# A change to a kernel

A Trainium2 kernel in Tile. Each change is traced through the code before it is run; then its result is given, and at the end why.

## The inputs

From the reference program:

~~~python
D_MODEL = 1024
BATCH = 1
SEQ = 1024
DEPTH = 1
DEC_BATCH = 1
DEC_SEQ = 512
PAST_LEN = 128
MIX_WIDTH = D_MODEL
MLA_HEADS = 8
QK_NOPE = 64
QK_ROPE = 32
V_HEAD = 64
MLA_WIDTH = MLA_HEADS * V_HEAD
Q_LORA = 256
KV_LORA = 256
FNET_GROUPS = 4
FNET_WIDTH = MIX_WIDTH - MLA_WIDTH
FNET_GROUP_DIM = FNET_WIDTH // FNET_GROUPS
IN_COLS = Q_LORA + KV_LORA + QK_ROPE + FNET_WIDTH
D_FF = 2816
CONV_W = 3
ROPE_THETA = 10000.0
RMS_EPS = 1e-6
Q_BLOCK = 128
ATTN_SCALE = 1.0 / math.sqrt(QK_NOPE + QK_ROPE)
kernel_name = "hybrid_mla_fnet_convffn_encoder"
_drawn_inputs = setup_inputs
def setup_inputs(seed: int = 0) -> dict:
    key = jax.random.key(seed)
    ks = jax.random.split(key, 20)
    f32 = jnp.float32
    def nrm(k, shape, fan_in):
        return jax.random.normal(k, shape, f32) * (fan_in ** -0.5)
    def gain(k, dim):
        return 1.0 + 0.02 * jax.random.normal(k, (DEPTH, dim), f32)
    return {
        "x_prompt": jax.random.normal(ks[0], (BATCH, SEQ, D_MODEL), f32),
        "x_sample": jax.random.normal(ks[1], (DEC_BATCH, DEC_SEQ, D_MODEL), f32),
        "g_pre_mix": gain(ks[2], D_MODEL),
        "w_in": nrm(ks[3], (DEPTH, D_MODEL, IN_COLS), D_MODEL),
        "g_q": gain(ks[4], Q_LORA),
        "w_uq": nrm(ks[5], (DEPTH, Q_LORA, MLA_HEADS * (QK_NOPE + QK_ROPE)), Q_LORA),
        "g_kv": gain(ks[6], KV_LORA),
        "w_ukv": nrm(ks[7], (DEPTH, KV_LORA, MLA_HEADS * (QK_NOPE + V_HEAD)), KV_LORA),
        "w_fnet": nrm(ks[8], (DEPTH, FNET_GROUPS, FNET_GROUP_DIM, FNET_GROUP_DIM), FNET_GROUP_DIM),
        "w_out": nrm(ks[9], (DEPTH, MIX_WIDTH, D_MODEL), MIX_WIDTH),
        "g_post_mix": gain(ks[10], D_MODEL),
        "g_pre_ffn": gain(ks[11], D_MODEL),
        "w_gate": nrm(ks[12], (DEPTH, D_MODEL, D_FF), D_MODEL),
        "w_up": nrm(ks[13], (DEPTH, D_MODEL, D_FF), D_MODEL),
        "conv_w": nrm(ks[14], (DEPTH, CONV_W, D_FF), CONV_W),
        "conv_b": 0.01 * jax.random.normal(ks[15], (DEPTH, D_FF), f32),
        "w_down": nrm(ks[16], (DEPTH, D_FF, D_MODEL), D_FF),
        "g_post_ffn": gain(ks[17], D_MODEL),
    }
def setup_inputs(seed=0):
    import zlib
    import numpy as np
    out = dict(_drawn_inputs(seed))
    spreads = {}
    factors = {'g_pre_mix': 3.33,
     'g_q': 8.0,
     'g_kv': 8.0,
     'g_post_mix': 3.536,
     'g_pre_ffn': 3.388,
     'conv_b': 22.834,
     'g_post_ffn': 17.762}
    for name, (base, spread) in spreads.items():
        noise = np.random.default_rng([zlib.crc32(name.encode()), seed]).standard_normal(out[name].shape)
        drawn = base * np.exp(spread * noise) if base else spread * noise
        out[name] = __import__('jax').numpy.asarray(drawn.astype(out[name].dtype))
    for name, factor in factors.items():
        out[name] = (out[name] * factor).astype(out[name].dtype)
    return out
~~~

## The kernel

This version passes the check below. Parts that the changes do not touch are left out, as marked.

~~~python
import math
from contextlib import ExitStack
import concourse.bass as bass
import concourse.tile as tile
from concourse import mybir
from concourse.masks import make_identity
from concourse._compat import with_exitstack
F32 = mybir.dt.float32
F32R = mybir.dt.float32r
AF = mybir.ActivationFunctionType
ALU = mybir.AluOpType
AX = mybir.AxisListType
PSUM = bass.MemoryType.PSUM
DRAM = bass.MemoryType.DRAM
P = 128
D = 1024
KT = D // P
S_LONG = 1024
S_SHORT = 512
HEADS = 8
NOPE = 64
ROPE = 32
LORA = 256
GROUPS = 4
D_FF = 2816
NJ = D_FF // P
EPS = 1e-6
ORDER = (7, 0, 1, 2, 3, 4, 5, 6)
ATTN_SCALE = 1.0 / math.sqrt(NOPE + ROPE)
NPG = 51
# ... lines 31 to 42 left out
):
    nc = tc.nc
    w_in, w_uq, w_ukv, w_fnet, w_out = w_in[0], w_uq[0], w_ukv[0], w_fnet[0], w_out[0]
    w_gate, w_up, conv_w, w_down = w_gate[0], w_up[0], conv_w[0], w_down[0]
    sb = ctx.enter_context(tc.tile_pool(name="sb", bufs=1))
    psp = ctx.enter_context(tc.tile_pool(name="psp", bufs=1, space=PSUM))
    dr = ctx.enter_context(tc.tile_pool(name="dr", bufs=1, space=DRAM))
    uid = [0]
    def nm(base):
        uid[0] += 1
        return f"{base}_{uid[0]}"
    def pg(shape, dt, base):
        return sb.tile(shape, dt, tag="pg", bufs=NPG, name=nm(base))
    def small(base, n=1, bufs=8):
        return sb.tile([P, n], F32, tag=f"sm_{base}", bufs=bufs, name=nm(base))
    def ps1(base):
        return psp.tile([P, 512], F32, tag="ps", bufs=4, name=nm(base))
    def ps2(base):
        return psp.tile([P, 1024], F32, tag="ps2", bufs=2, name=nm(base))
    def f32(ap):
        return ap.bitcast(F32)
    mm = nc.tensor.matmul
    def load(dst, src):
        nc.sync.dma_start(dst, src)
    def store(dst, src):
        nc.sync.dma_start(dst, src)
    pending = [[], []]
    def store_later(dst, src):
        pending[1].append((dst, src))
    def flush(keep=0):
        pending[0] += pending[1][:0 if keep else len(pending[1])]
        for dst, src in pending[0]:
            store(dst, src)
        pending[:] = [pending[1] if keep else [], []]
    def split(hi, lo, src, lo_eng=None):
        nc.scalar.copy(hi, src)
        (lo_eng or nc.gpsimd).tensor_tensor(out=lo, in0=src, in1=f32(hi), op=ALU.subtract)
    ident = sb.tile([P, P], F32, name="ident")
    make_identity(nc, ident)
    sel = sb.tile([P, P], F32, name="sel")
    mhalf = sb.tile([P, 2], F32, name="mhalf")
    nc.vector.memset(mhalf, -0.5)
    mone = sb.tile([P, 1], F32, name="mone")
    nc.vector.memset(mone, -1.0)
    par = sb.tile([P, P], F32, name="par")
    first_row = {}
    def load_params(col, entries):
        rows = pg([P, P], F32, "parr")
        row = 0
        for keys, ap, n in entries:
            load(rows[row:row + n, :], ap.rearrange("(k p) -> k p", p=P))
            step = n // len(keys)
            for i, key in enumerate(keys):
                first_row[key] = col + row + i * step
            row += n
        return col, row, rows
    def finish_params(col, row, rows):
        pt0 = ps1("pt0")
        nc.tensor.transpose(pt0[:, 0:row], rows[0:row, :], ident[0:row, 0:row])
        nc.vector.tensor_copy(par[:, col:col + row], pt0[:, 0:row])
    def param(key, i):
        c = first_row[key] + i
        return par[:, c:c + 1]
    def rstd(ss, n, cols=1):
        v = small("v", cols)
        nc.vector.tensor_scalar(out=v, in0=ss, scalar1=1.0 / n, scalar2=EPS, op0=ALU.mult, op1=ALU.add)
        r = small("r", cols)
        nc.gpsimd.tensor_tensor(out=r, in0=v, in1=mhalf[:, 0:cols], op=ALU.pow)
        return r
    def transposed_split(blocks, col, gcol, base):
        pt = ps1(base)
        for b in range(4):
            nc.tensor.transpose(pt[:, b * P:(b + 1) * P], blocks[b][:, col:col + P], ident)
        t = pg([P, 2, 512], F32R, base)
        nc.scalar.activation(t[:, 0, :], pt, AF.Copy, scale=gcol)
        nc.vector.scalar_tensor_tensor(out=t[:, 1, :], in0=pt, scalar=gcol, in1=f32(t[:, 0, :]), op0=ALU.mult, op1=ALU.subtract)
        return t
    def seq(x, y, S, tdft, name):
# ... lines 121 to 124 left out
        q.mixT = dr.tile([D, S], F32, name=f"mixT_{name}")
        q.x1 = dr.tile([S, D], F32, name=f"x1_{name}")
# ... lines 127 to 132 left out
    def load_x(q, c, blocks=range(4)):
        xs = []
        for b in blocks:
            t0 = c * 512 + b * P
            xb = pg([P, D], F32, "xb")
            load(xb, q.x[t0:t0 + P, :])
            xs.append(xb)
        return xs
    def norm_x(xs):
        for xb in xs:
            junk = pg([P, D], F32, "junk")
            ss = small("ss")
            nc.scalar.activation(junk, xb, AF.Square, accum_out=ss)
            r = rstd(ss, D)
            nc.vector.tensor_scalar(out=xb, in0=xb, scalar1=r, scalar2=None, op0=ALU.mult)
    def prep_win(w, k, raw, eng):
        hi = pg([P, 1024], F32R, "winh")
        lo = pg([P, 1024], F32R, "winl")
        split(hi, lo, raw, eng)
        w.t.append((hi, lo))
    def load_win(k):
        raw = pg([P, 1024], F32, "winr")
        load(raw[:, 0:512], w_in[k * P:(k + 1) * P, 0:512])
        load(raw[:, 512:1024], w_in[k * P:(k + 1) * P, 544:1056])
        return raw
    def prep_win_kr(w):
        krr = pg([P, KT, 32], F32, "krr")
        load(krr, w_in[:, 512:544].rearrange("(k p) c -> p k c", p=P))
        w.kr = pg([P, KT, P], F32R, "krw")
        nc.scalar.copy(w.kr[:, :, 0:32], krr)
        nc.gpsimd.tensor_tensor(out=w.kr[:, :, 64:96], in0=krr, in1=f32(w.kr[:, :, 0:32]), op=ALU.subtract)
        for o in (0, 64):
            nc.gpsimd.tensor_copy(w.kr[:, :, o + 32:o + 48], f32(w.kr[:, :, o + 16:o + 32]))
            nc.gpsimd.tensor_copy(w.kr[:, :, o + 48:o + 64], f32(w.kr[:, :, o:o + 16]))
    def transpose_blocks(xs, k, bs, t):
        pt = ps1("hT")
        n = len(bs) * P
        for i, b in enumerate(bs):
            nc.tensor.transpose(pt[:, i * P:(i + 1) * P], xs[b][:, k * P:(k + 1) * P], ident)
        s, g = slice(bs[0] * P, bs[0] * P + n), param("pre", k)
        nc.scalar.activation(t[:, 0, s], pt[:, 0:n], AF.Copy, scale=g)
        nc.vector.scalar_tensor_tensor(out=t[:, 1, s], in0=pt[:, 0:n], scalar=g, in1=f32(t[:, 0, s]), op0=ALU.mult, op1=ALU.subtract)
    def transpose_x1(xs, k):
        return transposed_split(xs, k * P, param("pre", k), "hT")
    def in_products(w, hT, bs, outs, ks=range(KT)):
        for k in ks:
            wh, wl = w.t[k]
            for b, o in zip(bs, outs):
                s = slice(b * P, (b + 1) * P)
                for part, ww in ((0, wh), (0, wl), (1, wh)):
                    for i in range(2):
                        mm(o[i], hT[k][:, part, s], ww[:, i * 512:(i + 1) * 512],
                           start=(k == 0 and part == 0 and ww is wh), stop=(k == KT - 1 and part == 1))
    def pair_out(wide):
        if wide:
            t = ps2("pc")
            return t[:, 0:512], t[:, 512:1024]
        return ps1("pc"), ps1("pf")
    def in_finish(q, c, b, o, cb):
# ... lines 192 to 196 left out
        for i in range(2):
            hs = slice(i * LORA, (i + 1) * LORA)
            nc.scalar.activation(cn[:, hs], pc[:, hs], AF.Square, accum_out=ss[:, i:i + 1])
        r = rstd(ss, LORA, 2)
        for i in range(2):
            hs = slice(i * LORA, (i + 1) * LORA)
            nc.vector.tensor_scalar(out=cn[:, hs], in0=pc[:, hs], scalar1=r[:, i:i + 1], scalar2=None, op0=ALU.mult)
        cb.append(cn)
        tb = c * 4 + b
        half = q.KB // 2
# ... lines 207 to 219 left out
    def key_rope(q, c, w, hT, cs4):
        pk = ps1("pk")
        for k in range(KT):
            mm(pk, w.kr[:, k, :], hT[k][:, 0, :], start=(k == 0), stop=False)
            mm(pk, w.kr[:, k, :], hT[k][:, 1, :], start=False, stop=(k == KT - 1))
        km = pg([P, 512], F32, "km")
        nc.vector.tensor_tensor(out=km, in0=pk, in1=cs4[:, c * 512:(c + 1) * 512], op=ALU.mult)
        return km
    def key_rope_finish(q, c, km):
        if q.kr is None:
            q.kr = pg([P, q.S], F32, "kr")
        pk2 = ps1("pk2")
        mm(pk2, sel, km, start=True, stop=True)
        nc.scalar.copy(q.kr[:, c * 512:(c + 1) * 512], pk2)
    def transpose_c(q, c, cb):
        for t in range(4):
            q.c[t][c] = transposed_split(cb, t * P, param("q", t) if t < 2 else param("kv", t - 2), "cT")
    def prep_fourier():
        w = Ctx()
        tb = pg([P, 2, P], F32, "dft")
        load(tb, t_dft.rearrange("t p c -> p t c"))
        wf = pg([P, GROUPS, P], F32, "wf")
        load(wf, w_fnet.rearrange("g p c -> p g c"))
        raw = pg([P, 2, GROUPS * P], F32, "abr")
        for i in range(2):
# ... lines 245 to 247 left out
        w.hi = pg([P, 2, GROUPS * P], F32R, "abh")
        w.lo = pg([P, 2, GROUPS * P], F32R, "abl")
        split(w.hi, w.lo, raw)
        return w
    def fourier_load(q, n):
        raw = pg([P, 2, q.tdft.shape[3]], F32, "tr")
        load(raw, q.tdft[n])
        q.traw[n] = raw
    def fourier_table(q, n, eng=None):
        w = q.tdft.shape[3]
        if 4 * w <= 1024:
            t = pg([P, 2, 2, w], F32R, "th")
            th, tl = t[:, 0], t[:, 1]
        else:
            th = pg([P, 2, w], F32R, "th")
            tl = pg([P, 2, w], F32R, "tl")
        split(th, tl, q.traw[n], eng)
        q.tab[n] = (th, tl)
    def fourier_operand(q, key):
        eh = pg([P, 2, 512], F32R, "eh")
        el = pg([P, 2, 512], F32R, "el")
        split(eh, el, q.fold[key], nc.vector)
        q.ops[key] = (eh, el)
    def fourier_fold(q):
        a, b = q.fold["s", 0], q.fold["s", 1]
        for key, op in (("e", ALU.add), ("o", ALU.subtract)):
            t = q.fold[key] = pg([P, 2, 512], F32, "ff")
            nc.gpsimd.tensor_tensor(out=t, in0=a, in1=b, op=op)
    def fourier_positions(q, g):
        H, Q = q.S // 2, q.S // 4
# ... lines 278 to 280 left out
        py = [ps1("py"), ps1("py")]
        def products(i, cols, terms, first, last):
            o = py[i][:, cols]
            for z, (key, j, n, m, tc) in enumerate(terms):
                (eh, el), (th, tl) = q.ops[key], q.tab[n]
                a = first and z == 0
                mm(o, eh[:, j, gs], th[:, m, tc], start=a, stop=False)
                mm(o, eh[:, j, gs], tl[:, m, tc], start=False, stop=False)
                mm(o, el[:, j, gs], th[:, m, tc], start=False, stop=(last and z == len(terms) - 1))
        full = slice(0, H)
        if q.C == 1:
# ... lines 292 to 299 left out
        for i in range(2):
            src, dh, dl = py[i][:, full], yh[:, :, i, :], yl[:, :, i, :]
            if q.C == 2 and i == 0:
                src = src.rearrange("p (c t j) -> p c t j", c=2, t=2)
                dh, dl = (t.rearrange("p t (j c) -> p c t j", c=2) for t in (dh, dl))
            else:
                src = src.rearrange("p (t j) -> p t j", t=2)
            nc.scalar.copy(dh, src)
            nc.vector.tensor_tensor(out=dl, in0=src, in1=f32(dh), op=ALU.subtract)
        return yh, yl
    def fourier_channels(q, g, w, y):
        S, H, Q = q.S, q.S // 2, q.S // 4
        norm = 1.0 / math.sqrt(S * P)
        gs = slice(g * P, (g + 1) * P)
        yh, yl = y
        yh2, yl2 = (t.rearrange("p t i j -> p t (i j)") for t in y)
        def product(o, i, yhi, ylo):
            mm(o, w.hi[:, i, gs], yhi, start=True, stop=False)
            mm(o, w.hi[:, i, gs], ylo, start=False, stop=False)
            mm(o, w.lo[:, i, gs], yhi, start=False, stop=True)
        pv = ps1("pv")
        product(pv[:, 0:H], 1, yh2[:, 1, :], yl2[:, 1, :])
        pu = ps1("pu")
        product(pu[:, 0:H], 0, yh2[:, 0, :], yl2[:, 0, :])
        px = ps1("px")
        product(px[:, 0:2], 0, yh2[:, 1, 0:2], yl2[:, 1, 0:2])
        vs = pg([P, H], F32, "vs")
        nc.scalar.mul(vs, pv[:, 0:H], norm)
        nc.vector.memset(vs[:, 0:1], 0.0)
        fT = pg([P, S], F32, "fT")
        def stt(o, a, b, op):
            nc.vector.scalar_tensor_tensor(out=o, in0=a, scalar=norm, in1=b, op0=ALU.mult, op1=op)
        stt(fT[:, 0:H:2], pu[:, 0:Q], vs[:, 0:Q], ALU.subtract)
        stt(fT[:, 1:H:2], pu[:, Q:H], vs[:, Q:H], ALU.subtract)
        stt(fT[:, S - 2:H:-2], pu[:, 1:Q], vs[:, 1:Q], ALU.add)
        stt(fT[:, S - 1:H:-2], pu[:, Q:H], vs[:, Q:H], ALU.add)
        nc.scalar.mul(fT[:, H:H + 1], px[:, 0:1], norm)
        store(q.mixT[512 + g * P:512 + (g + 1) * P, :], fT)
    def fourier_steps(q, w):
        y = [None] * GROUPS
        def positions(g):
            y[g] = fourier_positions(q, g)
        def channels(g):
            fourier_channels(q, g, w, y[g])
        steps = [lambda: positions(0)]
        for g in range(GROUPS):
            if g + 1 < GROUPS:
                steps.append(lambda g=g: positions(g + 1))
            steps.append(lambda g=g: channels(g))
        return steps
    def load_attention(ws, w, cols):
        for kt in range(2):
            raw = pg([P, HEADS, cols], F32, "wqkvr")
            load(raw, w[kt * P:(kt + 1) * P, :].rearrange("p (h c) -> p h c", h=HEADS))
            ws.append(raw)
    def prep_attention_kv(w, wkv):
        w.q, w.k, w.v = [], [], []
        for kt in range(2):
            raw = wkv[kt]
            t = pg([P, 2, HEADS, 64], F32R, "wv")
            split(t[:, 0], t[:, 1], raw[:, :, 64:128], nc.vector)
            w.v.append(t.rearrange("p t h c -> p t (h c)"))
            t = pg([P, 2, HEADS, 64], F32R, "wk")
            for d0, s0, n in ((0, ORDER[0], 1), (1, 0, HEADS - 1)):
                split(t[:, 0, d0:d0 + n], t[:, 1, d0:d0 + n], raw[:, s0:s0 + n, 0:64])
            w.k.append(t.rearrange("p t h c -> p t (h c)"))
    def prep_attention_q(w, wq):
        for kt in range(2):
            raw = wq[kt]
            arr = pg([P, HEADS, P], F32, "wqa")
            for odd in range(2):
                src = raw[:, odd::2, :]
                dst = arr[:, odd::2, :]
                n0, r0 = (0, 64) if odd else (64, 0)
                nc.vector.tensor_copy(dst[:, :, n0:n0 + 64], src[:, :, 0:64])
                nc.vector.tensor_copy(dst[:, :, r0:r0 + 32], src[:, :, 64:96])
                nc.vector.tensor_copy(dst[:, :, r0 + 32:r0 + 48], src[:, :, 80:96])
                nc.vector.tensor_copy(dst[:, :, r0 + 48:r0 + 64], src[:, :, 64:80])
            hi = pg([P, HEADS, P], F32R, "wqh")
            lo = pg([P, HEADS, P], F32R, "wql")
            split(hi, lo, arr)
            w.q.append((hi, lo))
        w.cs = []
        for i in range(2):
            t = pg([P, S_LONG], F32, "cs")
            load(t, t_rope[i])
            w.cs.append(t)
    def attention_values(q, w, blocks=None):
        for b in blocks or range(q.KB):
            c, s = b // 4, slice((b % 4) * P, (b % 4 + 1) * P)
            pv = ps1("pv")
            for kt in range(2):
                ct = q.c[2 + kt][c]
                mm(pv, ct[:, 0, s], w.v[kt][:, 0, :], start=(kt == 0), stop=False)
                mm(pv, ct[:, 0, s], w.v[kt][:, 1, :], start=False, stop=False)
                mm(pv, ct[:, 1, s], w.v[kt][:, 0, :], start=False, stop=(kt == 1))
            t = pg([P, 4, 4, 64], F32R, "vc")
            src = pv.rearrange("p (a b c) -> p a b c", a=4, b=2)
            nc.scalar.copy(t[:, :, 0:4:3, :], src)
            nc.vector.tensor_tensor(out=t[:, :, 1:3, :], in0=src, in1=f32(t[:, :, 0:4:3, :]), op=ALU.subtract)
            q.vc[b] = t.rearrange("p a b c -> p a (b c)")
    def attention_keys(q):
        S, C = q.S, q.C
        for odd in range(2):
            rows = slice(64, P) if odd else slice(0, 64)
            if C == 1:
                t = pg([P, 2, S], F32R, "kt")
                hi, lo = t[:, 0, :], t[:, 1, :]
            else:
                hi, lo = pg([P, S], F32R, "kt"), pg([P, S], F32R, "kt")
            nc.scalar.copy(hi[rows, :], q.kr[rows, :])
            nc.vector.tensor_tensor(out=lo[rows, :], in0=q.kr[rows, :], in1=f32(hi[rows, :]), op=ALU.subtract)
            q.ks.append((hi, lo))
    def project_k(q, w, i):
        for c in range(q.C):
            pk = ps1("pk")
            s0 = i * P
            for kt in range(2):
                ct = q.c[2 + kt][c]
                mm(pk, w.k[kt][:, 0, s0:s0 + P], ct[:, 0, :], start=(kt == 0), stop=False)
                mm(pk, w.k[kt][:, 0, s0:s0 + P], ct[:, 1, :], start=False, stop=False)
                mm(pk, w.k[kt][:, 1, s0:s0 + P], ct[:, 0, :], start=False, stop=(kt == 1))
            cc = slice(c * 512, (c + 1) * 512)
            for odd in (1, 0):
                rows = slice(0, 64) if odd else slice(64, P)
                hi, lo = q.ks[odd]
                nc.scalar.copy(hi[rows, cc], pk[rows, :])
                nc.vector.tensor_tensor(out=lo[rows, cc], in0=pk[rows, :], in1=f32(hi[rows, cc]), op=ALU.subtract)
    def project_q(q, w, h):
        S = q.S
        if q.C == 1:
            t = pg([P, 2, S], F32R, "qh")
            hi, lo = t[:, 0, :], t[:, 1, :]
        else:
            hi, lo = pg([P, S], F32R, "qh"), pg([P, S], F32R, "ql")
        for c in range(q.C):
            pq = ps1("pq")
            for kt in range(2):
                ct = q.c[kt][c]
                wh, wl = w.q[kt]
                mm(pq, wh[:, h, :], ct[:, 0, :], start=(kt == 0), stop=False)
                mm(pq, wh[:, h, :], ct[:, 1, :], start=False, stop=False)
                mm(pq, wl[:, h, :], ct[:, 0, :], start=False, stop=(kt == 1))
            cc = slice(c * 512, (c + 1) * 512)
            t = pg([P, 512], F32, "qt")
            nc.vector.tensor_tensor(out=t, in0=pq, in1=w.cs[h % 2][:, cc], op=ALU.mult)
            split(hi[:, cc], lo[:, cc], t, nc.vector if q.C == 1 else None)
        q.qt[h] = (hi, lo)
    def scores(q, h, c, b, pr):
        S = q.S
# ... lines 450 to 464 left out
    def transpose_p(q, prs, kb):
        pt = ps1("pt")
        for b in range(4):
            nc.tensor.transpose(pt[:, b * P:(b + 1) * P], prs[b][:, kb * P:(kb + 1) * P], ident)
        t = pg([P, 2, 512], F32R, "pT")
        nc.scalar.copy(t[:, 0, :], pt)
        nc.vector.tensor_tensor(out=t[:, 1, :], in0=pt, in1=f32(t[:, 0, :]), op=ALU.subtract)
        return t
    def values(q, h, kb, t, pa):
        st = q.vc[kb][:, h // 2, (h % 2) * P:(h % 2 + 1) * P]
        mm(pa, st, t[:, 0, :], start=(kb == 0), stop=False)
        mm(pa, st, t[:, 1, :], start=False, stop=(kb == q.KB - 1))
    def attention_finish(q, h, c, pa):
        rows, other = (slice(64, P), slice(0, 64)) if h % 2 else (slice(0, 64), slice(64, P))
        t = pg([P, 512], F32, "at")
        nc.scalar.copy(t[rows, :], pa[other, :])
        nc.vector.tensor_tensor(out=t[rows, :], in0=pa[rows, :], in1=t[rows, :], op=ALU.add)
        store(q.mixT[h * 64:(h + 1) * 64, c * 512:(c + 1) * 512], t[rows, :])
    def attention(seqs, w, late, hooks):
        units = [(q, h, c) for q in seqs for h in ORDER for c in range(q.C)]
        LAG = 4
        queue = []
        prev = None
        def weigh():
            q, h, c, kb, t, pa = queue.pop(0)
            values(q, h, kb, t, pa)
            if kb == q.KB - 1:
                attention_finish(q, h, c, pa)
        for i in range(len(units) + 1):
# ... lines 494 to 501 left out
            for b in range(4):
                if cur is not None:
# ... lines 504 to 512 left out
                    scores(q, h, c, b, pr)
                    prs.append(pr)
                    if after is not None and after[2] == 0:
                        if b == 0:
                            project_q(after[0], w, after[1])
                        if b == 3 and after[1] % 2 == 1 and after[1] != ORDER[0]:
                            project_k(after[0], w, (after[1] + 1) // 2)
                        if b == 3 and after[1] == ORDER[0]:
                            attention_keys(after[0])
                            project_k(after[0], w, 0)
                if prev is not None:
                    q, h, c, ps = prev
                    per = q.KB // 4
                    for kb in range(b * per, (b + 1) * per):
                        t = transpose_p(q, ps, kb)
                        if pa is None:
                            pa = ps1("pa")
                        queue.append((q, h, c, kb, t, pa))
                        if len(queue) > LAG:
                            weigh()
                if cur is None and b == 0:
                    rest()
            prev = (*cur, prs) if cur is not None else None
        while queue:
            weigh()
    def load_wout(k):
        raw = pg([P, D], F32, "wor")
        load(raw, w_out[k * P:(k + 1) * P, :])
        return raw
    def prep_wout(raw, eng=None):
        hi = pg([P, D], F32R, "woh")
        lo = pg([P, D], F32R, "wol")
        split(hi, lo, raw, eng)
        return hi, lo
    def broadcast_gain(g):
        t = pg([P, D], F32, "gb")
        load(t, g.to_broadcast([P, D]))
        return t
    def mix_load(q, c):
        raws = []
        for k in range(0, KT, 2):
            raw = pg([P, 2, 512], F32, "mtr")
            load(raw, q.mixT[k * P:(k + 2) * P, c * 512:(c + 1) * 512].rearrange("(k p) s -> p k s", p=P))
            raws.append(raw)
        return raws
    def mix_operands(raws):
        mt = []
        for k, raw in enumerate(raws):
            hi = pg([P, 2, 512], F32R, "mth")
            lo = pg([P, 2, 512], F32R, "mtl")
            split(hi, lo, raw, nc.vector if k % 2 else nc.gpsimd)
            mt += [(hi[:, 0], lo[:, 0]), (hi[:, 1], lo[:, 1])]
        return mt
    HALVES = (slice(0, 512), slice(512, 1024))
    def out_product(b, mt, w):
        s = slice(b * P, (b + 1) * P)
        pm = ps2("pm")
        for k in range(KT):
            ah, al = mt[k]
            wh, wl = w[k]
            for st, mv in ((ah, wh), (ah, wl), (al, wh)):
                for hs in HALVES:
                    mm(pm[:, hs], st[:, s], mv[:, hs], start=(k == 0 and st is ah and mv is wh), stop=(k == KT - 1 and st is al))
        return pm
    def out_finish(q, c, b, pm, gb):
        t0 = c * 512 + b * P
        xb = pg([P, D], F32, "xb")
        load(xb, q.x[t0:t0 + P, :])
        m = pg([P, D], F32, "m")
        ss = small("ss")
        nc.scalar.activation(m, pm, AF.Square, accum_out=ss)
        r = rstd(ss, D)
        nc.vector.scalar_tensor_tensor(out=m, in0=pm, scalar=r, in1=gb, op0=ALU.mult, op1=ALU.mult)
        nc.vector.tensor_tensor(out=xb, in0=xb, in1=m, op=ALU.add)
        store(q.x1[t0:t0 + P, :], xb)
        ss = small("ss")
        nc.scalar.activation(m, xb, AF.Square, accum_out=ss)
        r = rstd(ss, D)
        nc.vector.tensor_scalar(out=m, in0=xb, scalar1=r, scalar2=None, op0=ALU.mult)
        return m
    def out_block(q, c, b, mt, w, gb):
        return out_finish(q, c, b, out_product(b, mt, w), gb)
    def transpose_h2(q, c, hb):
        for k in range(KT):
            q.h2[k][c] = transposed_split(hb, k * P, param("ffn", k), "h2T")
    def tt(eng, o, a, b, op):
        eng.tensor_tensor(out=o, in0=a, in1=b, op=op)
    def combine_left(a11, a12, a21, a22, base, eng):
        s12, s34 = pg([P, 2, 512], F32, base), pg([P, 2, 512], F32, base)
        n = a11.shape[1]
        s = [t[:, i, 0:n] for t in (s12, s34) for i in range(2)]
        tt(eng, s[0], a21, a22, ALU.add)
        tt(eng, s[1], s[0], a11, ALU.subtract)
        tt(eng, s[2], a11, a21, ALU.subtract)
        tt(eng, s[3], a12, s[1], ALU.subtract)
        return s12, s34
    def combine_right(b11, b12, b21, b22, base, eng, eng2=None):
        t12, t34 = pg([P, 2, 512], F32, base), pg([P, 2, 512], F32, base)
        tt(eng, t12[:, 0, :], b12, b11, ALU.subtract)
        tt(eng, t12[:, 1, :], b22, t12[:, 0, :], ALU.subtract)
        tt(eng2 or eng, t34[:, 0, :], b22, b12, ALU.subtract)
        tt(eng2 or eng, t34[:, 1, :], b21, t12[:, 1, :], ALU.subtract)
        return t12, t34
    def operand(src, base, eng):
        t = pg([P, 2, 512], F32R, base)
        split(t[:, 0, :], t[:, 1, :], src, eng)
        return t
    NPAIR = NJ // 2
    A11, A12, A22, S1, S2, S3, S4 = range(7)
    left = [dr.tile([7, P, 768], F32, name=f"left_{p}") for p in range(NPAIR)]
    def load_weight(w, j):
        raw = pg([P, KT, P], F32, "wr")
        load(raw, w[:, j * P:(j + 1) * P].rearrange("(k p) c -> p k c", p=P))
        return raw
    def convolve(g, t, j, S):
        nc.scalar.activation(t, g, AF.Identity, scale=param("w1", j), bias=param("cb", j))
        nc.vector.scalar_tensor_tensor(out=t[:, 1:S], in0=g[:, 0:S - 1], scalar=param("w0", j), in1=t[:, 1:S], op0=ALU.mult, op1=ALU.add)
        nc.vector.scalar_tensor_tensor(out=t[:, 0:S - 1], in0=g[:, 1:S], scalar=param("w2", j), in1=t[:, 0:S - 1], op0=ALU.mult, op1=ALU.add)
        nc.scalar.activation(t, t, AF.Gelu_apprx_tanh)
    class ShortGateUp:
        AHEAD = 3
        def __init__(self, q):
            self.q = q
            self.order = [(kind, j) for j in range(NJ) for kind in "gu"]
            self.done = 0
            self.ready = {}
            self.pair = None
        def prepare(self, upto):
            while self.done < min(upto, len(self.order)):
                kind, j = key = self.order[self.done]
                raw = load_weight(w_gate if kind == "g" else w_up, j)
                hi = pg([P, KT, P], F32R, "wh")
                lo = pg([P, KT, P], F32R, "wl")
                split(hi, lo, raw, nc.vector if kind == "u" else nc.gpsimd)
                self.ready[key] = (hi, lo)
                self.done += 1
        def product(self, kind, j, o):
            self.prepare(self.order.index((kind, j)) + 1 + self.AHEAD)
            hi, lo = self.ready.pop((kind, j))
            for k in range(KT):
                for st, part in ((hi, 0), (hi, 1), (lo, 0)):
                    mm(o, st[:, k, :], self.q.h2[k][0][:, part, :], start=(k == 0 and st is hi and part == 0), stop=(k == KT - 1 and st is lo))
            return o
        def unit(self, j):
            S = self.q.S
# ... lines 658 to 665 left out
            if j % 2:
                p, H, ta = j // 2, S // 2, self.pair
                s = combine_left(ta[:, 0, 0:H], ta[:, 1, 0:H], ta[:, 0, H:S], ta[:, 1, H:S], "sa", nc.vector)
                o = left[p].rearrange("i p c -> p i c")[:, :, 512:768]
                store_later(o[:, A11:A12 + 1, :], ta[:, :, 0:H])
# ... lines 671 to 673 left out
    class LongGateUp:
        def __init__(self, q):
            self.q = q
            self.a = [[None] * 4 for _ in range(7)]
            self.raw, self.w = {}, {}
            self.t = None
        def left(self, kk, hb):
            a = []
            for c in range(2):
                t = pg([P, 2, 512], F32, "ha")
                for i in range(2):
# ... lines 685 to 690 left out
                    else:
                        nc.scalar.activation(t[:, i, :], pt, AF.Copy, scale=param("ffn", k))
                a.append(t)
            s12, s34 = combine_left(a[0][:, 0, :], a[0][:, 1, :], a[1][:, 0, :], a[1][:, 1, :], "hs", nc.vector)
            self.parts = ((A11, a[0][:, 0, :]), (A12, a[0][:, 1, :]), (A22, a[1][:, 1, :]),
                          (S1, s12[:, 0, :]), (S2, s12[:, 1, :]), (S3, s34[:, 0, :]), (S4, s34[:, 1, :]))
        def left_operands(self, kk, n):
            for i, src in self.parts[n]:
                self.a[i][kk] = operand(src, "hl", nc.vector if i % 2 else nc.gpsimd)
        def fetch(self, j):
            if j < NJ and j not in self.raw:
                self.raw[j] = load_weight(w_gate, j), load_weight(w_up, j)
        def weight_steps(self, j):
# ... lines 704 to 710 left out
            def step(n):
                if n == "b11":
                    box["t"] = combine_right(b11, b12, b21, b22, "wt", nc.gpsimd)
                t12, t34 = box["t"]
                src = dict(b11=b11, t2=t12[:, 1, :], b21=b21, t1=t12[:, 0, :], t3=t34[:, 0, :], t4=t34[:, 1, :], b22=b22)[n]
                w[n] = operand(src, "wx", nc.vector if n in ("t1", "b22") else nc.gpsimd)
            return [lambda n=n: step(n) for n in ("b11", "t2", "b21", "t1", "t3", "t4", "b22")]
        def product(self, o, i, w, start, stop):
            for kk in range(4):
                a, s = self.a[i][kk], slice(kk * P, (kk + 1) * P)
                for wp, ap in ((0, 0), (0, 1), (1, 0)):
                    mm(o, w[:, wp, s], a[:, ap, :], start=(start and kk == 0 and wp == 0 and ap == 0), stop=(stop and kk == 3 and wp == 1), skip_group_check=True)
        def unit(self, j, down=None):
            S = self.q.S
# ... lines 725 to 770 left out
            p, t1, t2 = j // 2, self.t, t
            s = combine_left(t1[:, 0:512], t2[:, 0:512], t1[:, 512:S], t2[:, 512:S], "sa", nc.vector)
            if down is not None:
                down.raw["aw", 0, p] = s[0][:, 0:1, :]
# ... lines 775 to 780 left out
    class Down:
        AHEAD = 9
        BLOCKS = (4, 5, 0, 1, 2, 3)
        ORDER = (
            (S1, "t1", True), (S2, "t2", True), (A22, "t4", True), (A11, (0, 0), True), (A12, (1, 0), False), (S3, "t3", True), (S4, (1, 1), True),
        )
        def __init__(self, short, long):
            self.rows = [(long, b * P, 512 + b * P) for b in range(4)] + [(short, b * P, 256 + b * P) for b in range(2)]
            self.keys = [(n, p) for n in range(7) for p in range(NPAIR)]
            self.done = self.fetched = 0
            self.raw, self.ready, self.comb = {}, {}, {}
        def fetch(self, upto):
            while self.fetched < min(upto, len(self.keys)):
                n, p = key = self.keys[self.fetched]
                i, what, _ = self.ORDER[n]
                if p % 2 == 0 and ("aw", n, p) not in self.raw:
                    self.raw["aw", n, p] = self.left(i, range(p, min(p + 2, NPAIR)), slice(0, 512), "raw")
                if p % 4 == 0:
                    self.raw["an", n, p] = self.left(i, range(p, min(p + 4, NPAIR)), slice(512, 768), "ran")
                rows = w_down[2 * p * P:(2 * p + 2) * P, :].rearrange("(i p) c -> p i c", p=P)
                if what == "t1":
                    t = pg([P, 2, 512], F32, "rb")
                    load(t, rows[:, 0, :].rearrange("p (h c) -> p h c", h=2))
                elif what == "t3":
                    t = pg([P, 2, 512], F32, "rb")
                    load(t, rows[:, :, 512:1024])
                else:
                    j, h = what if not isinstance(what, str) else (1, 1 if what == "t2" else 0)
                    t = pg([P, 512], F32, "rb")
                    load(t, rows[:, j, h * 512:(h + 1) * 512])
                self.raw["b", n, p] = t
                self.fetched += 1
        def left(self, i, ps, cols, base):
            ra = pg([P, len(ps), cols.stop - cols.start], F32, base)
            for z, p in enumerate(ps):
                load(ra[:, z, :], left[p][i, :, cols])
            return ra
        def both(self, ra, base):
            hi, lo = (pg(list(ra.shape), F32R, base) for _ in range(2))
            split(hi, lo, ra, nc.vector)
            return hi, lo
        def right(self, n, p, what):
# ... lines 823 to 825 left out
            if what == "t3":
                tt(nc.vector, rb[:, 1, :], rb[:, 1, :], rb[:, 0, :], ALU.subtract)
                return rb[:, 1, :]
            if what == "t1" and p % 2 == 0:
                self.comb[p // 2] = pg([P, 2, 512], F32, "tc")
            t = self.comb[p // 2][:, p % 2, :]
# ... lines 832 to 836 left out
        def prepare(self, upto):
            self.fetch(upto)
            while self.done < min(upto, len(self.keys)):
                n, p = self.keys[self.done]
                if p % 2 == 0:
                    self.wide = self.both(self.raw.pop(("aw", n, p)), "aw")
                if p % 4 == 0:
                    self.narrow = self.both(self.raw.pop(("an", n, p)), "an")
                w = operand(self.right(n, p, self.ORDER[n][1]), "bw", nc.gpsimd)
                self.ready[n, p] = ([t[:, p % 2, :] for t in self.wide], [t[:, p % 4, :] for t in self.narrow], w)
                self.done += 1
        def products(self, o, b, ops, start, stop):
            wide, narrow, w = ops
            (ah, al), s = (wide, b) if b < 4 else (narrow, b - 4)
            s = slice(s * P, (s + 1) * P)
            for st, wp in ((ah, 0), (ah, 1), (al, 0)):
                mm(o, st[:, s], w[:, wp, :], start=(start and st is ah and wp == 0), stop=(stop and st is al), skip_group_check=True)
        def banks(self):
            wide = ps2("po2")
            return [ps1("po") for _ in range(4)] + [wide[:, 0:512], wide[:, 512:1024]]
        def halves(self, base):
            t = [pg([P, 2, 512], F32, base) for _ in range(3)]
            return [t[b // 2][:, b % 2, :] for b in range(6)]
        def run(self):
# ... lines 861 to 863 left out
            for n in range(last):
                if self.ORDER[n][2]:
                    bk = self.banks()
                for p in range(NPAIR):
# ... lines 868 to 871 left out
                    for b in range(6):
                        self.products(bk[b], b, ops, self.ORDER[n][2] and p == 0, p == NPAIR - 1)
                    flush()
                    if n == 5 and p % 2 == 0:
                        self.start_first(c11[p // 2], ss[p // 2])
                if n == 0:
# ... lines 878 to 898 left out
                        nc.scalar.copy(c11[b], bk[b])
                elif n == 5:
                    c2 = {}
                    for b in blocks:
                        c2[b] = pg([P, 2, 512], F32, "c2")
                        for i, m in enumerate((m4, m5)):
                            tt(nc.vector, c2[b][:, i, :], bk[b], m[b], ALU.add)
            self.prepare(len(self.keys))
            bk = self.banks()
            flush()
            xb = self.residual(blocks[0], 1)
            for i, b in enumerate(blocks):
                nxt = self.residual(blocks[i + 1], 1) if i < 5 else None
                for p in range(NPAIR):
                    self.products(bk[b], b, self.ready[last, p], p == 0, p == NPAIR - 1)
                    if i < 3 and p in (2, 7):
                        k = blocks[2 * i + p // 7]
                        self.finish_second(k, c2[k])
                self.finish_first(b, bk[b], m5[b], c11[b], ss[b], xb)
                xb = nxt
        def residual(self, b, i):
            q, t0 = self.rows[b][0], self.rows[b][i]
            xb = pg([P, D], F32, "x1")
            load(xb, q.x1[t0:t0 + P, :])
            return xb
        def finish_second(self, b, c):
            q, _, t0 = self.rows[b]
            c = c.rearrange("p i c -> p (i c)")
            xb = self.residual(b, 2)
            ss = small("ss")
            nc.scalar.activation(self.junk, c, AF.Square, accum_out=ss)
            tt(nc.gpsimd, c, c, self.gb, ALU.mult)
            r = rstd(ss, D)
            nc.vector.scalar_tensor_tensor(out=xb, in0=c, scalar=r, in1=xb, op0=ALU.mult, op1=ALU.add)
            store(q.y[t0:t0 + P, :], xb)
        def start_first(self, c, ss):
            nc.scalar.activation(self.junk[:, 0:512], c, AF.Square, accum_out=ss[:, 0:1])
            tt(nc.gpsimd, c, c, self.gb[:, 0:512], ALU.mult)
        def finish_first(self, b, po, u, c11, ss, xb):
            q, t0, _ = self.rows[b]
            c = pg([P, 512], F32, "c12")
            tt(nc.vector, c, po, u, ALU.add)
            nc.scalar.activation(self.junk[:, 0:512], c, AF.Square, accum_out=ss[:, 1:2])
            sa = small("ss")
            tt(nc.vector, sa, ss[:, 0:1], ss[:, 1:2], ALU.add)
            tt(nc.vector if b in self.BLOCKS[-2:] else nc.gpsimd, c, c, self.gb[:, 512:1024], ALU.mult)
            r = rstd(sa, D)
            for h, hs in ((c11, HALVES[0]), (c, HALVES[1])):
                nc.vector.scalar_tensor_tensor(out=xb[:, hs], in0=h, scalar=r, in1=xb[:, hs], op0=ALU.mult, op1=ALU.add)
                store(q.y[t0:t0 + P, hs], xb[:, hs])
    short = seq(x_sample, y_sample, S_SHORT, t_dft_s, "s")
    long = seq(x_prompt, y_prompt, S_LONG, t_dft_l, "l")
    chunks = [(short, 0), (long, 0), (long, 1)]
    win = Ctx()
    win.t = []
    xs, raws = [], []
    for b in range(4):
        xs += load_x(*chunks[0], (b,))
        if b == 0:
            pre = load_params(0, [(("pre",), g_pre_mix[0], KT)])
        raws.append(load_win(b))
    raws += [load_win(k) for k in range(4, KT)]
    hT = [pg([P, 2, 512], F32R, "hT") for _ in range(KT)]
    first = [pair_out(True), pair_out(True)]
    norm_x(xs[0:1])
    finish_params(*pre)
    prep_win(win, 0, raws[0], nc.vector)
    transpose_blocks(xs, 0, (0,), hT[0])
    norm_x(xs[1:2])
    in_products(win, hT, (0,), first[0:1], (0,))
    prep_win(win, 1, raws[1], nc.vector)
    transpose_blocks(xs, 1, (0,), hT[1])
    in_products(win, hT, (0,), first[0:1], (1,))
    prep_win(win, 2, raws[2], nc.gpsimd)
    for k in range(2):
        transpose_blocks(xs, k, (1,), hT[k])
        in_products(win, hT, (1,), first[1:2], (k,))
    for k in range(2, KT):
        transpose_blocks(xs, k, (0, 1), hT[k])
        if k + 1 < KT:
            prep_win(win, k + 1, raws[k + 1], nc.gpsimd if k % 2 else nc.vector)
        in_products(win, hT, (0, 1), first, (k,))
        if k in (2, 3):
            norm_x(xs[k:k + 1])
        if k >= 4:
            for i in (2 * k - 8, 2 * k - 7):
                transpose_blocks(xs, i, (2, 3), hT[i])
    prep_win_kr(win)
    load(sel, t_sel)
    rest = load_params(KT, [
        (("ffn",), g_pre_ffn[0], KT), (("q",), g_q[0], 2), (("kv",), g_kv[0], 2),
        (("w0", "w1", "w2"), conv_w.rearrange("i f -> (i f)"), 3 * NJ), (("cb",), conv_b[0], NJ),
    ])
    cs4 = pg([P, S_LONG], F32, "cs4")
    load(cs4, t_rope[2])
    prev = None
    fs = []
    def between0():
        wf.append(prep_fourier())
        for n in range(2):
            fourier_load(short, n)
            fourier_table(short, n, nc.vector if n % 2 else nc.gpsimd)
        for key in "sd":
            fourier_operand(short, (key, 0))
        fs.extend(fourier_steps(short, wf[0]))
    def between1():
        for f in fs[:3]:
            f()
    def between2():
        for f in fs[3:7]:
            f()
        for n in (0, 2):
            fourier_load(long, n)
    def between3():
        fourier_fold(long)
        fs[7]()
    wf, wkvr, wqr = [], [], []
    wa = Ctx()
    between = [between0, between1, between2, between3]
    for i, (q, c) in enumerate(chunks):
        if i + 1 < len(chunks):
            xs = load_x(*chunks[i + 1])
        cb = Blocks()
        blocks = [0, 1, 2, 3]
        if i == 0:
            for b, o in enumerate(first):
                in_finish(q, c, b, o, cb)
            blocks = [2, 3]
        for b in blocks:
            o = pair_out(not (i == 0 and b == 2))
            in_products(win, hT, (b,), (o,))
            if b == 3 and i + 1 < len(chunks):
                nxt = [transpose_x1(xs, k) for k in range(2)]
            in_finish(q, c, b, o, cb)
            if b == 0 and i == 1:
                finish_params(*rest)
            if b == 0 and prev is not None:
                key_rope_finish(prev[0], prev[1], prev[3])
                transpose_c(*prev[:3])
            if b == 2 and i + 1 < len(chunks):
                norm_x(xs)
            if i == 1 and b == 0:
                load_attention(wkvr, w_ukv, NOPE + 64)
            if i == 1 and b == 1:
                prep_attention_kv(wa, wkvr)
            if i == 2:
                between[b]()
        cur = hT
        if i + 1 < len(chunks):
            hT = nxt + [transpose_x1(xs, k) for k in range(2, KT)]
        else:
            transpose_c(q, c, cb)
        km = key_rope(q, c, win, cur, cs4)
        prev = (q, c, cb, km)
    fourier_load(long, 1)
    load_attention(wqr, w_uq, NOPE + ROPE)
    fourier_table(long, 0)
    fourier_operand(long, ("d", 0))
    fourier_table(long, 2)
    for key in "eo":
        fourier_operand(long, key)
    attention_values(short, wa)
    key_rope_finish(prev[0], prev[1], prev[3])
    fourier_table(long, 1)
    fourier_operand(long, ("d", 1))
    for i, f in enumerate(fourier_steps(long, wf[0])):
        f()
        if i == 1:
            prep_attention_q(wa, wqr)
            attention_keys(short)
    project_k(short, wa, 0)
    project_q(short, wa, ORDER[0])
    gb1 = broadcast_gain(g_post_mix)
    wo = []
    hooks = {}
    def at(unit, f):
        hooks.setdefault(unit, []).append(f)
    box = {}
    raws = {}
    def wload(k):
        raws[k] = load_wout(k)
    def wsplit(k):
        wo.append(prep_wout(raws[k], nc.vector if k % 2 else nc.gpsimd))
    for k, load_at, split_at in (
        (0, (5, 0, 0), (5, 1, 2)), (1, (5, 1, 0), (6, 0, 2)), (2, (6, 1, 2), (7, 0, 0)), (3, (6, 1, 2), (7, 0, 1)),
        (4, (6, 1, 3), (7, 0, 2)), (5, (7, 0, 0), (7, 0, 3)), (6, (7, 0, 1), (7, 1, 0)), (7, (7, 0, 2), (7, 1, 1)),
    ):
        at(("l", *load_at), lambda k=k: wload(k))
        at(("l", *split_at), lambda k=k: wsplit(k))
    for b in range(8):
        at(("s", b // 2, 0, b % 2 * 2), lambda b=b: attention_values(long, wa, (b,)))
    at(("l", 7, 1, 0), lambda: box.update(mr=mix_load(short, 0), mt=[]))
    at(("l", 7, 1, 3), lambda: box["mt"].extend(mix_operands(box["mr"][0:2])))
    gu_short, gu_long = ShortGateUp(short), LongGateUp(long)
    def mix_short():
        mt = box["mt"]
        mt += mix_operands(box["mr"][2:4])
        hb = box["hb"] = []
        for b in range(3):
            hb.append(out_block(short, 0, b, mt, wo, gb1))
            if b == 1:
                gu_short.prepare(2)
        return lambda: hb.append(out_block(short, 0, 3, mt, wo, gb1))
    attention((short, long), wa, mix_short, hooks)
    short.h2 = [[None] for _ in range(KT)]
    transpose_h2(short, 0, box["hb"])
    hb = ([], [])
    steps = {}
    steps[1] = [lambda: box.update(mr=mix_load(long, 0))]
    steps[2] = [lambda: box.update(mt=mix_operands(box["mr"]))]
    def blocks(c, bs):
        for b in bs:
            hb[c].append(out_block(long, c, b, box["mt"], wo, gb1))
    def last_block():
        raws = mix_load(long, 1)
        pm = out_product(3, box["mt"], wo)
        box["mt"] = mix_operands(raws)
        hb[0].append(out_finish(long, 0, 3, pm, gb1))
    steps[3] = [lambda: blocks(0, range(2))]
    steps[4] = [lambda: blocks(0, (2,)), last_block]
    steps[5] = [lambda: blocks(1, range(2))]
    steps[6] = [lambda: blocks(1, range(2, 4))]
    for kk in range(4):
        steps[8 + 3 * kk] = [lambda kk=kk: gu_long.left(kk, hb)]
        steps[9 + 3 * kk] = [lambda kk=kk: gu_long.left_operands(kk, slice(0, 4))]
        steps[10 + 3 * kk] = [lambda kk=kk: gu_long.left_operands(kk, slice(4, 7))]
    steps.setdefault(NJ - 2, []).append(lambda: gu_long.fetch(0))
    steps.setdefault(NJ - 1, []).extend([lambda: [f() for f in gu_long.weight_steps(0)], lambda: gu_long.fetch(1)])
    for j in range(NJ):
        for f in steps.get(j, ()):
            f()
        gu_short.unit(j)
    down = Down(short, long)
    for j in range(NJ):
        gu_long.unit(j, down if j == NJ - 1 else None)
    down.run()
def _tables():
    import numpy as np
    f4 = np.float32
    pos = np.arange(S_LONG, dtype=f4)
    inv = (f4(10000.0) ** (-np.arange(0, ROPE, 2, dtype=f4) / f4(ROPE))).astype(f4)
    ang = (pos[:, None] * inv[None, :]).astype(f4)
    cos, sin = np.cos(ang).T.astype(f4), np.sin(ang).T.astype(f4)
# ... lines 1142 to 1153 left out
    for S in (S_LONG, S_SHORT):
        H, Q = S // 2, S // 4
# ... lines 1156 to 1159 left out
        se[:, 0] = np.where(n % 2, -1.0, 1.0)
        odd = np.concatenate([np.cos(ao), np.sin(ao)], 1).reshape(H // P, P, H)
        if S == S_SHORT:
            even = np.concatenate([np.cos(ae), se], 1).reshape(H // P, P, H)
            t = np.stack([even, odd], 2)
        else:
            even = np.concatenate([np.cos(ae[:, 0::2]), se[:, 0::2], np.cos(ae[:, 1::2]), se[:, 1::2]], 1)[:Q].reshape(Q // P, P, H)
            t = np.concatenate([odd, even]).reshape(3, 2, P, H).transpose(0, 2, 1, 3)
        out.append(np.ascontiguousarray(t).astype(f4))
    return out
_INS = ['x_prompt', 'x_sample', 'g_pre_mix', 'w_in', 'g_q', 'w_uq', 'g_kv', 'w_ukv', 'w_fnet', 'w_out',
        'g_post_mix', 'g_pre_ffn', 'w_gate', 'w_up', 'conv_w', 'conv_b', 'w_down', 'g_post_ffn']
_TABLES = ['t_rope', 't_sel', 't_dft', 't_dft_l', 't_dft_s']
_OUTS = [((1, S_LONG, D), 'float32'), ((1, S_SHORT, D), 'float32')]
def kernel(**inputs):
# ... lines 1175 to 1182 left out
    for name, a in feeds:
        arrays[f"in_{name}_dram"] = a
        args.append(nc.dram_tensor(f"in_{name}_dram", a.shape, _mybir.dt.from_np(a.dtype), kind="ExternalInput").ap())
    for i, (shape, dtype) in enumerate(_OUTS):
        dt = _mybir.dt.from_np(_np.dtype(dtype))
        args.append(nc.dram_tensor(f"out_{i}_dram", shape, dt, kind="ExternalOutput").ap())
# ... lines 1189 to 1193 left out
~~~

## The check

Each version is built for the chip and then run in the instruction-level simulator with its race detector on. The run must end, and the outputs must be finite and agree with the reference within bounds. A version can fail by a data race, a semaphore race, a deadlock, NaN or inf, wrong values, a read of memory that it has not written, or a refusal by the build. The simulator fills memory that was never written with NaN and refuses most reads of bytes that still belong to an earlier tile. Tile gives a tile its slot at its first write; tiles of one tag take their slots in the order in which the code first writes them, while other ready work may be reordered; a deadlock over slots is found when the kernel is built.

## Change 1, to the kernel above

~~~diff
--- before.py
+++ after.py
@@ -380,6 +380,7 @@
             split(hi, lo, arr)
             w.q.append((hi, lo))
         w.cs = []
+    def load_rope(w):
         for i in range(2):
             t = pg([P, S_LONG], F32, "cs")
             load(t, t_rope[i])
@@ -1041,6 +1042,10 @@
                 load_attention(wkvr, w_ukv, NOPE + 64)
             if i == 1 and b == 1:
                 prep_attention_kv(wa, wkvr)
+            if i == 1 and b == 1:
+                load_attention(wqr, w_uq, NOPE + ROPE)
+            if i == 1 and b == 2:
+                prep_attention_q(wa, wqr)
             if i == 2:
                 between[b]()
         cur = hT
@@ -1051,7 +1056,6 @@
         km = key_rope(q, c, win, cur, cs4)
         prev = (q, c, cb, km)
     fourier_load(long, 1)
-    load_attention(wqr, w_uq, NOPE + ROPE)
     fourier_table(long, 0)
     fourier_operand(long, ("d", 0))
     fourier_table(long, 2)
@@ -1064,7 +1068,7 @@
     for i, f in enumerate(fourier_steps(long, wf[0])):
         f()
         if i == 1:
-            prep_attention_q(wa, wqr)
+            load_rope(wa)
             attention_keys(short)
     project_k(short, wa, 0)
     project_q(short, wa, ORDER[0])
~~~

### Trace

1. The diff, hunk by hunk.
   - Hunk 1 cuts `prep_attention_q` after `w.cs = []`. The two `cs` loads become `load_rope(w)`.
   - Hunk 2 adds, in chunk i=1, `load_attention(wqr, ...)` at b=1 (two `pg` raws) and `prep_attention_q` at b=2 (two transient `arr` tiles, four tiles `wqh`/`wql`).
   - Hunk 3 removes the `load_attention(wqr, ...)` after the chunk loop.
   - Hunk 4 replaces the late `prep_attention_q` by `load_rope(wa)`.

2. Names. `w.q, w.k, w.v = [], [], []` runs in `prep_attention_kv` at i=1, b=1, so `w.q` exists at b=2. `wf, wkvr, wqr = [], [], []` and `wa = Ctx()` precede the loop. `w.cs = []` is set at b=2 and `load_rope` appends twice before `project_q(short, wa, ORDER[0])` reads `w.cs[h % 2]`. Each name is bound before its reader.

3. Operands. `prep_attention_q` keeps its own instructions: four VectorE copies SBUF to SBUF per parity, a ScalarE copy, and a GpSimd subtract on SBUF. None touches PSUM, so GpSimd stays legal. `arr` is filled completely: even heads get 64..127 from `r0`=0 and `n0`=64 as (64, 0) swapped, that is 0:64 by n0 or r0 and the other half by its partner. No unwritten byte reaches `split`.

4. What is the slot cost? All these tiles share tag `pg` with `NPG = 51`, one 4 KiB slot each. Raws and `arr` end after the splits, but `w.q` holds four [P, 8, 128] tiles (4 KiB each) until the last `project_q`, well after the loop. So four slots are added across the end of chunk 1 and all of chunk 2.

5. Tiles live at the end of chunk i=1 that are still to be read later:
   - `win.t`: 8 × 2 = 16, read again in chunk 2.
   - `win.kr` 1 and `cs4` 1, read by both remaining `key_rope` calls.
   - current `hT`: 8, read by `key_rope(q, c, win, cur, cs4)`.
   - `xs`: 4, read by every `transpose_x1` up to k=7.
   - `short.c`: 4, from `transpose_c` at b=0.
   - `short.kr`: 1.
   - `w.v` and `w.k`: 4.

   Printed sum: 39.

6. The hidden lines of `in_finish` decide the rest, so only a floor is taken. `fourier_operand(short, (key, 0))` for "sd" in chunk 2 needs two [P, 2, 512] folds of short: 2 slots. Four `cn` blocks, spanning columns 0..511 in fp32, wait for `transpose_c` in chunk 2: 8 KiB, at least 2 slots. Four blocks of long's Fourier half must leave PSUM, 8 KiB, at least 2 slots. Could they live in another tag? 51 × 4 KiB is 204 KiB of about 208 KiB usable, so 8 KiB more does not fit outside `pg`. Floor: 39 + 6 = 45.

7. Next operand. `hT = nxt + [transpose_x1(xs, k) for k in range(2, KT)]` needs eight more before `key_rope` in code order. Before the change: 45 + 8 = 53, two over 51. Does that stall the passing code? k=6 and k=7 wait for slots, their `pt` tiles hold two of the four `ps` banks, and `pk = ps1("pk")` takes another. The `key_rope` matmuls read `cur`, finish, and free eight slots. So the passing code gets through by this reordering, which agrees with its passing.

8. After the change: 45 + 4 = 49, plus two from `nxt` = 51. All slots are taken. The tiles for k=2..7, six of them, have no slot.
   - `transposed_split` first writes `pt` for k=2, 3, 4, 5; this fills the four `ps` buffers.
   - Each `pt` is freed only after `nc.scalar.activation(t[:, 0, :], pt, ...)` and the following `scalar_tensor_tensor`, both of which need the `t` slot.
   - `pk` stands behind the `pt` of k=6 and k=7 in tag order, so it gets no bank.

9. Can anything else release a `pg` slot? `cur` needs `key_rope`, hence `pk`. `xs` needs the transposes up to k=7, hence `ps`. `win.t`, `cs4`, `win.kr`, `cn` and the folds have readers in chunk 2, which needs the new `hT` or later `ps` tiles. `w.q` is read by `project_q`, later still. Tag `ps2` frees no `pg`. The wait closes on itself: slot → `key_rope` → `pk` → `pt` → slot.

10. Values, had it run: the same tensors are produced from the same inputs, and Tile orders the moved accesses, so neither a race nor wrong numbers shows. Storage size is unchanged since `bufs` is fixed.

11. Forecast: four early `w.q` tiles push the overhang in `pg` from two tiles to six, more than the four `ps` banks can bridge, and the build should find a deadlock over slots. The remaining doubt is the floor in step 6, which depends on lines left out of `in_finish` and the `Blocks` class.

Verdict before the run: it deadlocks (chance of passing: 10 in 100).

### Result

The version deadlocked.

~~~text
DeadlockException: Deadlock detected!
Tile hT_207_1059 (needed by I-1060, InstActivation from kernel.py::117) is waiting for a slot of tag 'pg' of pool 'sb' (bufs=51); all of that tag's slots are held by cT_151_750, cT_153_758, cT_155_766, cT_157_774, cn_142_726, cn_171_909, cs4_78_398, fd_98_491, fs_97_490, hT_117_580, hT_119_588, hT_124_607, hT_126_615, hT_128_623, hT_130_631, hT_132_639, hT_134_647, hT_200_1033, hT_202_1041, kr_148_741, krw_76_384, winh_29_144, winh_36_166, winh_39_180, winh_44_209, winh_51_238, winh_58_267, winh_63_298, winh_68_329, winl_30_145, winl_37_167, winl_40_181, winl_45_210, winl_52_239, winl_59_268,  [cut]
Tile hT_214_1086 (needed by I-1087, InstMatmult from kernel.py::115) is waiting for a slot of tag 'ps' of pool 'psp' (bufs=4); all of that tag's slots are held by hT_206_1054, hT_208_1062, hT_210_1070, hT_212_1078.
Tile pc_269_1375 (needed by I-1376, InstMatmult from kernel.py::184) is waiting for a slot of tag 'ps2' of pool 'psp' (bufs=2); all of that tag's slots are held by pc_220_1121, pc_252_1253.
If the tiles on a line above must be live at the same time, raise bufs= for their tag or give some of them another tag.
  line 1193, in kernel: with _tile.TileContext(nc, schedule_with_timeline_sim=True) as tc:
~~~

## Trying a fix

Steps 8 and 9 found it: hT_207_1059 is the k=2 operand lacking one of 51 `pg` slots; hT_206, 208, 210 and 212 hold the four `ps` banks, stopping hT_214. The `pg` list is cut. Preparing after block 3's products of chunk 2, when `win.t` ends, avoids it.

~~~diff
--- before.py
+++ after.py
@@ -1043,7 +1043,6 @@
             if i == 1 and b == 1:
                 prep_attention_kv(wa, wkvr)
-            if i == 1 and b == 1:
+            if i == 2 and b == 3:
                 load_attention(wqr, w_uq, NOPE + ROPE)
-            if i == 1 and b == 2:
                 prep_attention_q(wa, wqr)
             if i == 2:
~~~

Chunk 1 returns to the passing version's slot demand. At the new place the sixteen `win.t` tiles have had their last reader, against four kept `w.q` tiles and at most four transients. `load_rope` stays late, so `w.cs` adds nothing early. The new risk is four slots held through the long Fourier tables and operands; a count gives about 42 there, though folds and `cn` likely rest on left-out lines. Chance of passing: 87 in 100.

The patched version passed the check.

The patched version passed, so keeping the four weight tiles out of chunk 1 removes this deadlock; it was not run on a chip. The patch cures the fault. It gives up the q preparation in chunk 1, but still prepares before the chunk loop ends. The forecast's "about 42" rests partly on left-out lines and no run shows it. Calling `key_rope` before the k=2 to 7 transposes is another place, untested.

## Why change 1 failed

By the statement of the check, tiles of one tag are first written in code order. A bank asked for by the reader that would free slots therefore queues behind every bank asked for earlier, even those whose own readers wait for a slot. The first kernel has the same `hT` and `pk` lines; there the four slots that the change fills with long-lived weights in chunk 1 were free.

On a chip. The build stops while the instructions are being ordered, so no program exists and nothing reaches a chip.

The trace in hindsight. The trace's forecast was right, and steps 8 and 9 decided it. Step 6 rested on left-out `in_finish` lines. The result settles two `cn` slots (cn_142, cn_171) and short's two folds (fs_97, fd_98); the two for long's half lie in the cut part or elsewhere, so that share stays unproven. The printed part of the list names no `wqh` or `wql` tile either; that these four hold slots follows from the code and agrees with the patch's pass. Step 3 is false where "even heads get 64..127 from `r0`=0": `n0`=64 fills 64..127 and `r0`=0 fills 0..63; coverage is still complete. Step 9 is wrong about the folds: their reader `fourier_operand` needs no `hT` or `ps` tile, but new `pg` tiles that queue behind hT_207, so the wait stays closed. Step 7's account of how the first kernel drained is inferred, not shown in a run. The pass of the patched version fits the slot account but does not prove its total.

To carry over. When a change moves the writing of long-lived tiles earlier in a shared tag, add them to the tiles live at each later point, and check whether the reader that frees slots needs a bank queued behind tiles still waiting for those slots.
